# A change to a kernel

A Trainium2 kernel in raw Bass for eight cores. Each change is traced through the code before it is run; then its result is given, and at the end why.

## The inputs

From the reference program:

~~~python
D_MODEL = 1024
BATCH = 8
SEQ = 2048
DEPTH = 1
DEC_BATCH = 128
DEC_SEQ = 1
GLA_HEADS = 4
GLA_DK = 128
GLA_DV = 256
GLA_RANK = 16
GLA_TAU = 16.0
HGRN_HEADS = 8
HGRN_EXPAND = 128
HGRN_DV = 128
CHUNK = 64
DEEPNORM_ALPHA = (2.0 * DEPTH) ** 0.25
DEEPNORM_BETA = (8.0 * DEPTH) ** -0.25
NORM_EPS = 1e-5
GLA_K = GLA_HEADS * GLA_DK
GLA_V = GLA_HEADS * GLA_DV
HGRN_K = HGRN_HEADS * HGRN_EXPAND
HGRN_V = HGRN_HEADS * HGRN_DV
SPLITS = (GLA_K, GLA_K, GLA_V, GLA_V, GLA_RANK, HGRN_K, HGRN_K, HGRN_V, HGRN_V, D_MODEL, D_MODEL)
IN_DIM = int(sum(SPLITS))
SPLIT_POINTS = [int(s) for s in np.cumsum(SPLITS)[:-1]]
def setup_inputs(seed: int = 0) -> dict:
    key = jax.random.key(seed)
    ks = jax.random.split(key, 16)
    f32 = jnp.float32
    nrm = lambda k, shape, s: (jax.random.normal(k, shape, f32) * s)
    return {
        "x_prompt": nrm(ks[0], (BATCH, SEQ, D_MODEL), 1.0),
        "x_sample": nrm(ks[1], (DEC_BATCH, DEC_SEQ, D_MODEL), 1.0),
        "state_gla": nrm(ks[2], (DEPTH, DEC_BATCH, GLA_HEADS, GLA_DK, GLA_DV), 1.0),
        "state_hgrn": nrm(ks[3], (DEPTH, DEC_BATCH, HGRN_HEADS, HGRN_EXPAND, HGRN_DV), 0.5),
        "w_in": nrm(ks[4], (DEPTH, D_MODEL, IN_DIM), D_MODEL ** -0.5),
        "w_gate_lr": nrm(ks[5], (DEPTH, GLA_RANK, GLA_K), GLA_RANK ** -0.5),
        "b_gate_lr": nrm(ks[6], (DEPTH, GLA_K), 0.1),
        "gla_norm_g": 1.0 + nrm(ks[7], (DEPTH, GLA_HEADS, GLA_DV), 0.02),
        "w_br_gla": nrm(ks[8], (DEPTH, GLA_V, D_MODEL), DEEPNORM_BETA * GLA_V ** -0.5),
        "hgrn_lb_param": nrm(ks[9], (DEPTH + 1, HGRN_K), 0.1),
        "hgrn_norm_g": 1.0 + nrm(ks[10], (DEPTH, HGRN_HEADS, HGRN_DV), 0.02),
        "w_br_hgrn": nrm(ks[11], (DEPTH, HGRN_V, D_MODEL), DEEPNORM_BETA * HGRN_V ** -0.5),
        "w_out": nrm(ks[12], (DEPTH, D_MODEL, D_MODEL), DEEPNORM_BETA * D_MODEL ** -0.5),
        "ln_g": 1.0 + nrm(ks[13], (DEPTH, D_MODEL), 0.02),
        "ln_b": nrm(ks[14], (DEPTH, D_MODEL), 0.02),
    }
~~~

## The kernel

This version passes the check below. Parts that the changes do not touch are left out, as marked.

~~~python
import numpy as np
import concourse.bass as bass
import concourse.mybir as mybir
from concourse.bass_utils import run_bass_kernel_spmd
F32 = mybir.dt.float32
BF16 = mybir.dt.bfloat16
AF = mybir.ActivationFunctionType
ALU = mybir.AluOpType
NCORES = 8
D = 1024
T = 2048
NS = 16
TT = T + NS
NBLK = 4
BLK = 512
GA_OFF = 3072
HQ_OFF = 3088
HF_OFF = HQ_OFF + 1024
HI_OFF = HQ_OFF + 2048
HR_OFF = HQ_OFF + 3072
MGA_OFF = HQ_OFF + 4096
MGB_OFF = MGA_OFF + 1024
ALPHA = 2.0 ** 0.25
EPS = 1e-5
QSC = 128.0 ** -0.5
class Sig:
    def __init__(self, nc, name, known):
        self.s = nc.alloc_semaphore(name)
        self.n = 0
        self.events = {}
        self.known = known.get(name)
    def up(self, *tag, by=1):
        self.n += by
        self.events[tag] = self.n
        return by
    def at(self, *tag):
        return 1 if self.known is None else self.known[tag]
# ... lines 38 to 51 left out
    def i(self, h):
        return self.s % 2 if self.gla else h
    def vs(self, h):
        return slice(0, 256) if self.gla else slice(h * 128, (h + 1) * 128)
class SBAlloc:
    def __init__(self, nc):
        self.nc = nc
        self.cur = (nc.sbuf_base + 63) // 64 * 64
        self.top = nc.sbuf_top
    def alloc(self, name, shape, dtype):
        size = 2 if dtype == BF16 else 4
        for s in shape[1:]:
            size *= s
        size = (size + 63) // 64 * 64
        assert self.cur + size <= self.top, (name, self.cur, size, self.top)
        t = self.nc.alloc_sbuf_tensor_at(name, list(shape), dtype, offset=self.cur)
        self.cur += size
        return t
def build_program(known):
    nc = bass.Bass("TRN2", target_bir_lowering=False)
    dt_in = lambda n, s: nc.dram_tensor(n, list(s), F32, kind="ExternalInput").ap()
    dt_out = lambda n, s: nc.dram_tensor(n, list(s), F32, kind="ExternalOutput").ap()
# ... lines 74 to 91 left out
    R = nc.alloc_psum_tensor("R", [128, 2048], F32)
    O = nc.alloc_psum_tensor("O", [128, 1024], F32)
    X = nc.alloc_psum_tensor("X", [128, 1024], F32)
    sb = SBAlloc(nc)
# ... lines 96 to 99 left out
    ident_b = sb.alloc("identb", [128, 128], BF16)
    U4 = sb.alloc("U4", [128, 4, 128], BF16)
# ... lines 102 to 128 left out
    region2 = sb.cur
    sq = [sb.alloc(f"sq{i}", [128, 512], F32) for i in range(2)]
    g = [sb.alloc(f"g{i}", [128, 512], F32) for i in range(2)]
    region3 = sb.cur
    sb.cur = region
    wga = sb.alloc("wga", [128, 8, 16], BF16)
    wlr = sb.alloc("wlr", [16, 512], BF16)
    gaT = sb.alloc("gaT", [16, TT], BF16)
    assert sb.cur <= region2 + 4096
    sb.cur = region3
    Eb = [sb.alloc(f"Eb{i}", [128, 4, 128], F32) for i in range(2)]
    keT = [sb.alloc(f"keT{i}", [128, 4, 128], BF16) for i in range(2)]
    QI = [sb.alloc(f"QI{i}", [128, 4, 256], BF16) for i in range(2)]
    ATb = [sb.alloc(f"ATb{i}", [128, 4, 128], BF16) for i in range(2)]
    kd = [sb.alloc(f"kd{i}", [128, 4, 128], BF16) for i in range(2)]
    vbf = [sb.alloc(f"vbf{i}", [128, 4, 256], BF16) for i in range(2)]
    G = [sb.alloc(f"G{i}", [128, 2, 512], F32) for i in range(2)]
    P = sb.alloc("P", [128, 4, 256], F32)
    Sbf = [sb.alloc(f"Sbf{i}", [128, 4, 256], BF16) for i in range(2)]
    sqr = sb.alloc("sqr", [128, 2, 512], BF16)
    rst = sb.alloc("rst", [128, 2, 512], F32)
    EbL = [[sb.alloc(f"EbL{i}{h}", [128, 4], F32) for h in range(2)] for i in range(4)]
    fin = sb.alloc("fin", [128, 256], F32)
    S0 = [sb.alloc(f"S0{i}", [128, 4, 256], F32) for i in range(2)]
    S0b = sb.alloc("S0b", [128, 4, 256], BF16)
# ... lines 154 to 156 left out
    sb.cur = region
# ... lines 158 to 171 left out
    sb.cur = (nc.sbuf_base + 63) // 64 * 64 + 8 * TT * 2 + 16 * TT * 2
    xt = [sb.alloc(f"xt{i}", [128, D], F32) for i in range(8)]
    sigs = {}
    def sig(name):
        sigs[name] = Sig(nc, name, known)
        return sigs[name]
    steps = [Step(s) for s in range(32)]
    NSTEP = 32
    ntile = T // 128 + 1
    tb = [0, 413, 826, 1239, 1652, TT]
    items = [(dc, b) for dc in range(2) for b in range(3)] + [(0, 3), (1, 3), (0, 4), (1, 4)]
    items += [(dc, b) for dc in range(2, 8) for b in range(5)]
    last_of = [max(k for k, it in enumerate(items) if it[0] == dc) for dc in range(8)]
    ld_c = sig("ld_c")
    ld_lbp, ld_wga, ld_wlr, ld_gc = sig("ld_lbp"), sig("ld_wga"), sig("ld_wlr"), sig("ld_gc")
    ld_x = [sig(f"ld_x{b}") for b in range(5)]
    ld_w = [[sig(f"ld_w{i}_{j}") for j in range(4)] for i in range(2)]
    ld_S0 = [sig(f"ld_S0{i}") for i in range(2)]
    st_S0 = [sig(f"st_S0{i}") for i in range(2)]
    ld_kr, ld_vr = sig("ld_kr"), sig("ld_vr")
    st_fin = sig("st_fin")
    ld_fw = [sig(f"ld_fw{i}") for i in range(4)]
    ld_wo, ld_lng, ld_lnb = sig("ld_wo"), sig("ld_lng"), sig("ld_lnb")
    ld_xt = [sig(f"ld_xt{i}") for i in range(8)]
    st_y = [sig(f"st_y{i}") for i in range(8)]
    const_pool, const_dve, lb_act = sig("const_pool"), sig("const_dve"), sig("lb_act")
    fill_done, mm1_done, u_done = sig("fill_done"), sig("mm1_done"), sig("u_done")
    o_done, ssq_done, smp_done = sig("o_done"), sig("ssq_done"), sig("smp_done")
    f1_done, f2_done = sig("f1_done"), sig("f2_done")
    ga_act, silu_act, gate_act = sig("ga_act"), sig("silu_act"), sig("gate_act")
    sq_act, rstd_act, s_act = sig("sq_act"), sig("rstd_act"), sig("s_act")
    th_act, norm_act, warm_act = sig("th_act"), sig("norm_act"), sig("warm_act")
    mask_dve, kd_dve, st_dve = sig("mask_dve"), sig("kd_dve"), sig("st_dve")
    v_dve, scan_dve, ke_dve = sig("v_dve"), sig("scan_dve"), sig("ke_dve")
    qe_dve, on_dve, s_dve = sig("qe_dve"), sig("on_dve"), sig("s_dve")
    s0_dve, so_dve, son_dve = sig("s0_dve"), sig("so_dve"), sig("son_dve")
    mrg_dve, z_dve, ln_dve = sig("mrg_dve"), sig("z_dve"), sig("ln_dve")
    ebl_pool, qe_pool, conv_pool = sig("ebl_pool"), sig("qe_pool"), sig("conv_pool")
    t1_pool, s0b_pool, fin_pool = sig("t1_pool"), sig("s0b_pool"), sig("fin_pool")
    mt_pool, y_pool = sig("mt_pool"), sig("y_pool")
    ring = []
    bank_of = {}
    def group_step(k):
        return 4 * (k // 4) + 2 + k % 4
    def sp_program(e):
        e.dma_start(out=negb[:], in_=bgl_d).then_inc(ld_c.s, ld_c.up(by=16))
        e.dma_start(out=lbp[:], in_=lbp_d).then_inc(ld_lbp.s, ld_lbp.up(by=16))
        e.dma_start(out=gcol[:], in_=ng_d).then_inc(ld_gc.s, ld_gc.up(by=16))
        e.wait_ge(fill_done.s, fill_done.at("v", 0, 0))
        for k in range(2):
            sp_load(e, k)
        sp_rows(e, 0)
        for k in range(32):
            sl = k % 2
            e.wait_ge(s0_dve.s, s0_dve.at(k, 3))
            e.dma_start(out=s1_d[k // 4, :, 4 * (k % 4):4 * (k % 4) + 4, :], in_=S0[sl][:]).then_inc(
                st_S0[sl].s, st_S0[sl].up(k, by=16))
            if k + 1 < 32:
                sp_rows(e, k + 1)
            if k % 4 == 2:
                u = k // 4
                e.wait_ge(fin_pool.s, fin_pool.at(u, 0 if u < 4 else 1))
                e.dma_start(out=pf_d[u], in_=fin[:]).then_inc(st_fin.s, st_fin.up(u, by=16))
            if k + 2 < 32:
                e.wait_ge(st_S0[sl].s, st_S0[sl].at(k))
                e.wait_ge(s0b_pool.s, s0b_pool.at(k))
                sp_load(e, k + 2)
        e.wait_ge(st_fin.s, st_fin.at(7))
        for i in range(2):
            e.wait_ge(st_S0[i].s, st_S0[i].at(30 + i))
        e.wait_ge(son_dve.s, son_dve.at(7, 1))
        e.wait_ge(smp_done.s, smp_done.at("ro", 31))
        e.wait_ge(on_dve.s, on_dve.at(31, 1))
        e.dma_start(out=lng[:], in_=lng_d).then_inc(ld_lng.s, ld_lng.up(by=16))
        e.dma_start(out=lnb[:], in_=lnb_d).then_inc(ld_lnb.s, ld_lnb.up(by=16))
        e.wait_ge(f1_done.s, f1_done.at(last_of[5], 3))
        for ti in range(4):
            sp_x(e, ti)
        e.wait_ge(f1_done.s, f1_done.at(len(items) - 1, 3))
        for ti in range(4, 7):
            sp_x(e, ti)
        for ti in range(ntile):
            if ti + 7 < ntile:
                sp_x(e, ti + 7)
            r0 = ti * 128
            m = min(128, TT - r0)
            e.wait_ge(y_pool.s, y_pool.at(ti))
            e.dma_start(out=y_d[r0:r0 + m, :], in_=xt[ti % 8][0:m, :]).then_inc(
                st_y[ti % 8].s, st_y[ti % 8].up(ti, by=16))
        for i in range(8):
            e.wait_ge(st_y[i].s, st_y[i].at(ntile - 1 - (ntile - 1 - i) % 8))
    def sp_load(e, k):
        e.dma_start(out=S0[k % 2][:], in_=s0_d[k // 4, :, 4 * (k % 4):4 * (k % 4) + 4, :]).then_inc(
            ld_S0[k % 2].s, ld_S0[k % 2].up(k, by=16))
    def sp_rows(e, k):
        u, r = k // 4, 4 * (k % 4)
        p = u % 2
        nk = 128 if u < 4 else 256
        if k > 0:
            e.wait_ge(smp_done.s, smp_done.at("out", k - 1, 1))
        e.wait_ge(s_dve.s, s_dve.at("kt", u))
        e.dma_start(out=krow[:, :, 0:nk], in_=s_kt[p][r:r + 4, 0:nk]).then_inc(ld_kr.s, ld_kr.up(k, by=16))
        e.dma_start(out=vrow[:], in_=s_v[p][r:r + 4, :]).then_inc(ld_vr.s, ld_vr.up(k, by=16))
    def sp_x(e, ti):
        r0 = ti * 128
        m = min(128, TT - r0)
        if ti >= 8:
            e.wait_ge(st_y[ti % 8].s, st_y[ti % 8].at(ti - 8))
        e.dma_start(out=xt[ti % 8][0:m, :], in_=xtok_d[r0:r0 + m, :]).then_inc(
            ld_xt[ti % 8].s, ld_xt[ti % 8].up(ti, by=16))
    def pool_program(e):
        e.dma_start(out=wga[:].rearrange("p c t -> p (c t)"), in_=wga_d).then_inc(ld_wga.s, ld_wga.up(by=16))
        e.dma_start(out=wlr[:], in_=wlr_d).then_inc(ld_wlr.s, ld_wlr.up(by=16))
        e.dma_start(out=xT[:, :, 0:BLK], in_=xb_d[0].rearrange("p (c t) -> p c t", c=8)).then_inc(
            ld_x[0].s, ld_x[0].up(by=16))
# ... lines 287 to 293 left out
        e.memset(ident_f[:], 1.0).then_inc(const_pool.s, const_pool.up("i1"))
        e.memset(U4[:], 1.0).then_inc(const_pool.s, const_pool.up("u1"))
        e.memset(msk[:], 1.0).then_inc(const_pool.s, const_pool.up("m1"))
        e.memset(ones_g[:], 1.0 / 256.0).then_inc(const_pool.s, const_pool.up("og"))
# ... lines 298 to 302 left out
        e.affine_select(out=U4[:], in_=U4[:], pattern=[[0, 4], [1, 128]], compare_op=ALU.is_ge, fill=0.0,
                        base=0, channel_multiplier=-1).then_inc(const_pool.s, const_pool.up("U4"))
        e.wait_ge(const_pool.s, const_pool.at("m1"))
        e.memset(msk[:, :, 0:1], 0.0).then_inc(const_pool.s, const_pool.up("msk"))
        pool_ebl(e, steps[0], 0)
        for s in range(NSTEP + 1):
# ... lines 309 to 327 left out
                if s + 1 < 16:
                    pool_ebl(e, steps[s + 1], 0)
                pool_samples(e, s)
            elif st is not None:
                pool_samples(e, s)
                for h in range(2):
                    pool_ebl(e, st, h)
                    e.wait_ge(gate_act.s, gate_act.at(s, h, "E"))
                    if p is not None and s > 16:
                        e.wait_ge(o_done.s, o_done.at(s - 1, h))
                    elif s == 16:
                        e.wait_ge(o_done.s, o_done.at(s - 1, 1))
                    e.tensor_tensor(QI[h][:, :, 0:128], sq[h][:].rearrange("p (c t) -> p c t", t=128), Eb[h][:],
                                    op=ALU.mult).then_inc(qe_pool.s, qe_pool.up(s, h))
            else:
                pool_copy(e, 30)
            if p is not None and st is not None:
                pool_t1(e, p)
        for k, (dc, b) in enumerate(items):
            t0, n = tb[b], tb[b + 1] - tb[b]
            if k == 2:
                pool_copy(e, 31)
                pool_t1(e, steps[31])
                e.wait_ge(on_dve.s, on_dve.at(31, 1))
            e.wait_ge(mrg_dve.s, mrg_dve.at(k, 1))
# ... lines 353 to 370 left out
    def pool_t1(e, p):
        for j in range(2):
            e.wait_ge(rstd_act.s, rstd_act.at(p.s, "r"))
            e.tensor_tensor(G[p.w2][:, j, :], G[p.w2][:, j, :], rst[:, 0 if p.gla else j, :], op=ALU.mult).then_inc(
                t1_pool.s, t1_pool.up(p.s, j))
    def pool_weights(e, u, j):
        src = wg_d[u] if u < 4 else wh_d[u - 4]
        e.dma_start(out=wu[u % 2][:, j * 2048:(j + 1) * 2048], in_=src[:, j * 2048:(j + 1) * 2048]).then_inc(
            ld_w[u % 2][j].s, ld_w[u % 2][j].up(u, by=16))
    def pool_fw(e, dc):
        i = dc % 4
        e.dma_start(out=wu[i // 2][:, (i % 2) * 4096:(i % 2 + 1) * 4096], in_=fw_d[dc]).then_inc(
            ld_fw[i].s, ld_fw[i].up(dc, by=16))
    def pool_ebl(e, st, h):
        e.wait_ge(gate_act.s, gate_act.at(st.s, h, "E"))
        e.tensor_copy(EbL[st.s % 4][h][:], Eb[st.i(h)][:, :, 127]).then_inc(ebl_pool.s, ebl_pool.up(st.s, h))
    def pool_conv(e, p, h):
        ebl = EbL[p.s % 4][h]
        e.wait_ge(ebl_pool.s, ebl_pool.at(p.s, h))
        e.wait_ge(st_dve.s, st_dve.at(p.s, h, 3))
        for j in (range(2) if p.gla else (h,)):
            vs = slice(j * 128, (j + 1) * 128)
            e.tensor_tensor(Sbf[p.w2][:, :, vs], P[:, :, vs], ebl[:].unsqueeze(2).broadcast_to([128, 4, 128]),
                            op=ALU.mult).then_inc(conv_pool.s, conv_pool.up(p.s, j))
        if p.b == 3:
            vs = p.vs(h)
            if p.u > 0:
                e.wait_ge(st_fin.s, st_fin.at(p.u - 1))
            e.tensor_tensor(fin[:, vs], P[:, 3, vs], ebl[:, 3:4].broadcast_to([128, p.dv]), op=ALU.mult).then_inc(
                fin_pool.s, fin_pool.up(p.u, h))
    def pool_samples(e, s):
        for k in range(32):
            if group_step(k) == s:
                pool_copy(e, k)
    def pool_copy(e, k):
        e.wait_ge(s0_dve.s, s0_dve.at(k, 3))
        if k > 0:
            e.wait_ge(smp_done.s, smp_done.at("ro", k - 1))
        e.tensor_copy(S0b[:], S0[k % 2][:]).then_inc(s0b_pool.s, s0b_pool.up(k))
    def pe_bank(e, key, reader, *tag):
        n = len(ring)
        if n >= 4:
            before, before_tag = ring[n - 4]
            e.wait_ge(before.s, before.at(*before_tag))
        ring.append((reader, tag))
        bank_of[key] = R[:, n % 4 * 512:(n % 4 + 1) * 512]
        return bank_of[key]
    def pe_pair(e, key, reader, *tag):
        if len(ring) % 2:
            ring.append(ring[-4])
        n = len(ring)
        for i in range(2):
            if n >= 4:
                before, before_tag = ring[n - 4 + i]
                e.wait_ge(before.s, before.at(*before_tag))
        ring.extend([(reader, tag)] * 2)
        bank_of[key] = R[:, n % 4 * 512:(n % 4 + 2) * 512].rearrange("p (c t) -> p c t", t=256)
        return bank_of[key]
    def pe_program(e):
        e.wait_ge(ld_x[0].s, ld_x[0].at())
        e.wait_ge(ld_wga.s, ld_wga.at())
        pe_ga(e, 0)
        e.wait_ge(ld_wlr.s, ld_wlr.at())
        pe_a(e, steps[0])
        e.wait_ge(const_pool.s, const_pool.at("oh"))
        e.wait_ge(const_dve.s, const_dve.at("qi", 1))
        for s in range(NSTEP):
            st = steps[s]
            p = steps[s - 1] if s > 0 else None
            if st.gla:
                pe_gla(e, st, p)
            else:
                pe_hgrn(e, st, p)
        pe_merge(e)
        pe_final(e)
    def pe_gla(e, st, p):
        s = st.s
        pe_fm(e, st, "q", 0)
# ... lines 449 to 499 left out
    def pe_ga(e, b):
        n = BLK if b < 4 else NS
        bank = pe_bank(e, ("ga", b), ga_act, b)
        for c in range(8):
            mm = e.matmul(bank[0:16, 0:n], lhsT=wga[:, c, :], rhs=xT[:, c, b * BLK:b * BLK + n], start=(c == 0),
                          stop=(c == 7))
        mm.then_inc(fill_done.s, fill_done.up("ga", b))
    def pe_a(e, st):
        bank = pe_bank(e, ("a", st.s), gate_act, st.s, 0, "x")
        e.wait_ge(ga_act.s, ga_act.at(st.b))
        e.matmul(bank, lhsT=wlr[:, st.u * 128:(st.u + 1) * 128], rhs=gaT[:, st.t0:st.t0 + BLK], start=True,
                 stop=True).then_inc(fill_done.s, fill_done.up("a", st.s))
    def pe_wait_weights(e, st, base):
        if st.b == 0:
            e.wait_ge(ld_w[st.slot][base // 2048].s, ld_w[st.slot][base // 2048].at(st.u))
    def pe_fm(e, st, name, h):
# ... lines 516 to 527 left out
        bank = pe_bank(e, (name, st.s, h), reader, *tag)
        for c in range(8):
            col = base + c * width + h * 128
            mm = e.matmul(bank, lhsT=wu[st.slot][:, col:col + 128], rhs=xT[:, c, st.t0:st.t0 + BLK], start=(c == 0),
                          stop=(c == 7))
        mm.then_inc(fill_done.s, fill_done.up(name, st.s, h))
    def pe_v(e, st, i):
        if i == 0:
            pe_wait_weights(e, st, st.wv)
        bank = pe_bank(e, ("v", st.s, i), v_dve, st.s, i)
        for j in range(2):
            for c in range(8):
                t0 = st.t0 + (2 * i + j) * 128
                mm = e.matmul(bank[:, j * 256:(j + 1) * 256], lhsT=xT[:, c, t0:t0 + 128],
                              rhs=wu[st.slot][:, st.wv + c * 256:st.wv + (c + 1) * 256], start=(c == 0), stop=(c == 7))
        mm.then_inc(fill_done.s, fill_done.up("v", st.s, i))
    def pe_mm1(e, p, h):
        i = p.i(h)
        e.wait_ge(ke_dve.s, ke_dve.at(p.s, h))
        if p.gla:
            e.wait_ge(qe_dve.s, qe_dve.at(p.s, 0))
        else:
            e.wait_ge(qe_pool.s, qe_pool.at(p.s, h))
        bank = pe_pair(e, ("m", p.s, h), kd_dve, p.s, h)
        for c in range(4):
            mm = e.matmul(bank[:, c, :], lhsT=keT[i][:, c, :], rhs=QI[i][:, c, :], start=True, stop=True)
        mm.then_inc(mm1_done.s, mm1_done.up(p.s, h))
    def pe_update(e, p, h):
        i = p.i(h)
        vs = p.vs(h)
        e.wait_ge(kd_dve.s, kd_dve.at(p.s, h))
        if h == 0:
            e.wait_ge(v_dve.s, v_dve.at(p.s, 1))
            if p.s > 0:
                e.wait_ge(rstd_act.s, rstd_act.at(p.s - 1, "ln"))
        for c in range(4):
            x0 = c * 256 if p.gla else h * 512 + c * 128
            e.matmul(X[:, x0:x0 + p.dv], lhsT=kd[i][:, c, :], rhs=vbf[p.w2][:, c, vs], start=True, stop=True).then_inc(
                u_done.s, u_done.up(p.s, h, c))
    def pe_output(e, p, h):
        i = p.i(h)
        e.wait_ge(mask_dve.s, mask_dve.at(p.s, h))
        for j in (range(2) if p.gla else (h,)):
            e.wait_ge(conv_pool.s, conv_pool.at(p.s, j))
            if p.s > 0:
                e.wait_ge(on_dve.s, on_dve.at(p.s - 1, j))
            for c in range(4):
                out = O[:, j * 512 + c * 128:j * 512 + (c + 1) * 128]
                first = p.b == 0 and c == 0
                mm = e.matmul(out, lhsT=vbf[p.w2][:, c, j * 128:(j + 1) * 128], rhs=ATb[i][:, c, :], start=True,
                              stop=first)
                if not first:
                    prev = Sbf[1 - p.w2][:, 3, j * 128:(j + 1) * 128] if c == 0 else Sbf[p.w2][:, c - 1,
                                                                                               j * 128:(j + 1) * 128]
                    mm = e.matmul(out, lhsT=prev, rhs=QI[i][:, c, 0:128], start=False, stop=True)
            mm.then_inc(o_done.s, o_done.up(p.s, j))
    def pe_ssq(e, p):
        e.wait_ge(sq_act.s, sq_act.at(p.s, 0))
        if p.gla:
            e.matmul(X[:, 0:512], lhsT=ones_g[:], rhs=sqr[:, 0, :], start=True, stop=False)
            mm = e.matmul(X[:, 0:512], lhsT=ones_g[:], rhs=sqr[:, 1, :], start=False, stop=True)
        else:
            e.matmul(X[:, 0:512], lhsT=ones_h[:], rhs=sqr[:, 0, :], start=True, stop=True)
            e.wait_ge(sq_act.s, sq_act.at(p.s, 1))
            mm = e.matmul(X[:, 512:1024], lhsT=ones_h[:], rhs=sqr[:, 1, :], start=True, stop=True)
        mm.then_inc(ssq_done.s, ssq_done.up(p.s))
    def pe_early(e, s):
        for k in range(32):
            if group_step(k) == s - 1:
                pe_readout(e, k)
    def pe_mid(e, s):
        st = steps[s]
        for k in range(32):
            if group_step(k) == s:
                pe_outer(e, k)
        if st.b == 0:
            pe_sample(e, st.u)
    def pe_late(e, s):
        if s % 4 == 1:
            pe_keys(e, s // 4)
        if s % 4 == 2 and s >= 6:
            pe_sample_ssq(e, (s - 6) // 4)
    def pe_sample(e, u):
        st = steps[4 * u]
        bank = pe_bank(e, ("smp", u), s_dve, "v", u)
# ... lines 613 to 630 left out
        for c in range(8):
            mm = e.matmul(bank[0:NS, 256:512], lhsT=xT[:, c, T:TT], rhs=w[:, st.wv + c * 256:st.wv + (c + 1) * 256],
                          start=(c == 0), stop=(c == 7))
        mm.then_inc(smp_done.s, smp_done.up("p", u))
    def pe_keys(e, u):
        p = u % 2
        e.wait_ge(s_dve.s, s_dve.at("kb", u))
        bank = pe_bank(e, ("kt", u), s_dve, "kt", u)
        for h in range(1 if u < 4 else 2):
            mm = e.matmul(bank[0:NS, h * 128:(h + 1) * 128], lhsT=s_kb[p][:, h, :], rhs=ident_b[:], start=True,
                          stop=True)
        mm.then_inc(smp_done.s, smp_done.up("kt", u))
    def pe_outer(e, k):
        u = k // 4
        e.wait_ge(ld_kr.s, ld_kr.at(k))
        e.wait_ge(ld_vr.s, ld_vr.at(k))
        for i in range(2):
            bank = pe_bank(e, ("out", k, i), s0_dve, k, 2 * i + 1)
            for j in range(2):
# ... lines 650 to 653 left out
                else:
                    for h in range(2):
                        hs = slice(h * 128, (h + 1) * 128)
                        mm = e.matmul(bank[:, j * 256 + h * 128:j * 256 + (h + 1) * 128], lhsT=krow[:, n, hs],
                                      rhs=vrow[:, n, hs], start=True, stop=True)
            mm.then_inc(smp_done.s, smp_done.up("out", k, i))
    def pe_readout(e, k):
        u = k // 4
        p = u % 2
        e.wait_ge(s0b_pool.s, s0b_pool.at(k))
        bank = pe_bank(e, ("ro", k), so_dve, k)
        for n in range(4):
            for j in range(2):
                q = 4 * (k % 4) + n
                mm = e.matmul(bank[:, j * 4 + n:j * 4 + n + 1], lhsT=S0b[:, n, j * 128:(j + 1) * 128],
                              rhs=s_qb[p][:, 0 if u < 4 else j, q:q + 1], start=True, stop=True)
        mm.then_inc(smp_done.s, smp_done.up("ro", k))
    def pe_sample_ssq(e, u):
        e.wait_ge(s_act.s, s_act.at("sq", u))
        bank = pe_bank(e, ("ssq", u), s_act, "ln", u)
        if u < 4:
            e.matmul(bank[:, 0:NS], lhsT=ones_g[:], rhs=s_sq[:, 0, :], start=True, stop=False)
            mm = e.matmul(bank[:, 0:NS], lhsT=ones_g[:], rhs=s_sq[:, 1, :], start=False, stop=True)
        else:
            mm = e.matmul(bank[:, 0:2 * NS], lhsT=ones_h[:], rhs=s_sq[:].rearrange("p j t -> p (j t)"), start=True,
                          stop=True)
        mm.then_inc(smp_done.s, smp_done.up("ssq", u))
    def pe_merge(e):
        p = steps[31]
        for k, (dc, b) in enumerate(items):
# ... lines 684 to 686 left out
            for i in range(4):
# ... lines 688 to 714 left out
                for c in range(8):
# ... lines 716 to 719 left out
                    mm = e.matmul(bank[:, 0:n], lhsT=w[:, w0 + c * 128:w0 + (c + 1) * 128], rhs=rhs, start=(c == 0),
                                  stop=(c == 7))
                mm.then_inc(f1_done.s, f1_done.up(k, i))
    def pe_final(e):
        e.wait_ge(ld_wo.s, ld_wo.at())
        for ti in range(ntile):
# ... lines 726 to 731 left out
            for hh in range(2):
                for c in range(8):
                    mm = e.matmul(bank[0:m, hh * 512:(hh + 1) * 512], lhsT=mT[:, c, r0:r0 + m],
                                  rhs=wo[:, c, hh * 512:(hh + 1) * 512], start=(c == 0), stop=(c == 7))
            mm.then_inc(f2_done.s, f2_done.up(ti))
    def act_program(e):
        e.wait_ge(const_dve.s, const_dve.at("lbdiff"))
        e.activation(out=c0[:], in_=c2[:], func=AF.Tanh, scale=0.5).then_inc(lb_act.s, lb_act.up("th"))
        e.wait_ge(const_dve.s, const_dve.at("lb"))
# ... lines 741 to 800 left out
        for ti in range(ntile):
# ... lines 802 to 807 left out
            e.activation(out=sqj[0:m, :], in_=x[0:m, :], func=AF.Square, bias=nm[ti % 4][0:m, :],
                         accum_out=vs2[ti % 4][0:m, :]).then_inc(norm_act.s, norm_act.up(ti, "sq"))
            e.wait_ge(norm_act.s, norm_act.at(ti, "sq"))
            e.activation(out=r[0:m, 0:1], in_=vs2[ti % 4][0:m, :], func=AF.Ln, scale=1.0 / D,
                         bias=eps2[0:m, :]).then_inc(norm_act.s, norm_act.up(ti, "ln"))
# ... lines 813 to 818 left out
    def act_normed(e, ti):
        m = min(128, TT - ti * 128)
        x, r = xt[ti % 8], rs2[ti % 4]
        e.wait_ge(ln_dve.s, ln_dve.at(ti, "shift"))
        e.activation(out=x[0:m, :], in_=x[0:m, :], func=AF.Identity, scale=r[0:m, 0:1], bias=r[0:m, 1:2]).then_inc(
            norm_act.s, norm_act.up(ti, "x"))
    def act_ga(e, b):
        t0, n = (b * BLK, BLK) if b < 4 else (T, NS)
        e.wait_ge(fill_done.s, fill_done.at("ga", b))
        e.activation(out=gaT[:, t0:t0 + n], in_=bank_of["ga", b][0:16, 0:n], func=AF.Copy).then_inc(
            ga_act.s, ga_act.up(b))
    def act_silu_r(e, st, j):
        e.wait_ge(fill_done.s, fill_done.at("r", st.s, j))
        if st.s >= 2:
            e.wait_ge(on_dve.s, on_dve.at(st.s - 2, j))
        e.activation(out=G[st.w2][:, j, :], in_=bank_of["r", st.s, j], func=AF.Silu).then_inc(
            silu_act.s, silu_act.up(st.s, "r", j))
    def act_gla_gate(e, st):
# ... lines 837 to 839 left out
        if s >= 2:
            e.wait_ge(ke_dve.s, ke_dve.at(s - 2, 0))
        e.activation(out=g[i][:], in_=bank_of["a", s], func=AF.Exp, scale=-1.0, bias=negb[:, st.u:st.u + 1]).then_inc(
            gate_act.s, gate_act.up(s, 0, "x"))
        e.wait_ge(gate_act.s, gate_act.at(s, 0, "x"))
# ... lines 845 to 853 left out
    def act_squares(e, p):
        e.wait_ge(o_done.s, o_done.at(p.s, 1))
        e.activation(out=sqr[:].rearrange("p j t -> p (j t)"), in_=O[:], func=AF.Square).then_inc(
            sq_act.s, sq_act.up(p.s, 0))
    def act_square(e, p, h):
        e.wait_ge(o_done.s, o_done.at(p.s, h))
        e.activation(out=sqr[:, h, :], in_=O[:, h * 512:(h + 1) * 512], func=AF.Square).then_inc(
            sq_act.s, sq_act.up(p.s, h))
    def act_rstd(e, p):
        n = 512 if p.gla else 1024
        r = rst[:].rearrange("p j t -> p (j t)")[:, 0:n]
        e.wait_ge(ssq_done.s, ssq_done.at(p.s))
        if p.s > 0:
            e.wait_ge(t1_pool.s, t1_pool.at(p.s - 1, 1))
        e.activation(out=r, in_=X[:, 0:n], func=AF.Ln, scale=1.0, bias=eps_t[:]).then_inc(
            rstd_act.s, rstd_act.up(p.s, "ln"))
        e.wait_ge(rstd_act.s, rstd_act.at(p.s, "ln"))
        e.activation(out=r, in_=r, func=AF.Exp, scale=-0.5).then_inc(rstd_act.s, rstd_act.up(p.s, "r"))
# ... lines 872 to 885 left out
    def act_sample_square(e, u):
        e.wait_ge(so_dve.s, so_dve.at(4 * u + 3))
        e.activation(out=s_sq[:], in_=so[u % 2][:], func=AF.Square).then_inc(s_act.s, s_act.up("sq", u))
    def act_sample_second(e, s):
        if s % 4 == 1:
# ... lines 891 to 912 left out
    def act_sample_rstd(e, u):
        n = 1 if u < 4 else 2
        e.wait_ge(smp_done.s, smp_done.at("ssq", u))
        if u > 0:
            e.wait_ge(s_dve.s, s_dve.at("t", u - 1))
        e.activation(out=s_rs[:, 0:n, :].rearrange("p j t -> p (j t)"), in_=bank_of["ssq", u][:, 0:n * NS],
                     func=AF.Ln, scale=1.0, bias=eps_t[:]).then_inc(s_act.s, s_act.up("ln", u))
        e.wait_ge(s_act.s, s_act.at("ln", u))
        e.activation(out=s_rs[:, 0:n, :], in_=s_rs[:, 0:n, :], func=AF.Exp, scale=-0.5).then_inc(
            s_act.s, s_act.up("r", u))
    def act_merge(e):
        p = steps[31]
        e.wait_ge(ke_dve.s, ke_dve.at(31, 1))
        e.wait_ge(qe_pool.s, qe_pool.at(31, 1))
        for k, (dc, b) in enumerate(items):
# ... lines 928 to 944 left out
    def dve_program(e):
        e.memset(eps_t[:], EPS).then_inc(const_dve.s, const_dve.up("eps"))
        e.memset(one_t[:], 1.0).then_inc(const_dve.s, const_dve.up("one"))
        e.memset(eps2[:], EPS / (ALPHA * ALPHA)).then_inc(const_dve.s, const_dve.up("eps2"))
        e.wait_ge(ld_c.s, ld_c.at())
        e.tensor_scalar(negb[:], negb[:], -1.0, None, op0=ALU.mult).then_inc(const_dve.s, const_dve.up("negb"))
        e.wait_ge(ld_lbp.s, ld_lbp.at())
        e.tensor_tensor(c2[:], lbp[:, 0:8], lbp[:, 8:16], op=ALU.subtract).then_inc(
            const_dve.s, const_dve.up("lbdiff"))
        e.wait_ge(lb_act.s, lb_act.at("th"))
        e.tensor_scalar(c1[:], c0[:], -0.25, 0.25, op0=ALU.mult, op1=ALU.add).then_inc(
            const_dve.s, const_dve.up("c1"))
        e.tensor_scalar(nc1[:], c0[:], 0.25, -0.25, op0=ALU.mult, op1=ALU.add).then_inc(
            const_dve.s, const_dve.up("nc1"))
        e.tensor_scalar(c2[:], c0[:], 0.25, 0.75, op0=ALU.mult, op1=ALU.add).then_inc(
            const_dve.s, const_dve.up("lb"))
        e.wait_ge(const_pool.s, const_pool.at("ident"))
        e.tensor_copy(ident_b[:], ident_f[:]).then_inc(const_dve.s, const_dve.up("identb"))
        e.wait_ge(const_dve.s, const_dve.at("identb"))
        for i in range(2):
            e.tensor_copy(QI[i][:, :, 128:256], ident_b[:].unsqueeze(1).broadcast_to([128, 4, 128])).then_inc(
                const_dve.s, const_dve.up("qi", i))
        e.wait_ge(const_pool.s, const_pool.at("msk"))
        e.wait_ge(ld_gc.s, ld_gc.at())
        dve_scan(e, steps[0], 0)
        for s in range(NSTEP):
            st = steps[s]
            p = steps[s - 1] if s > 0 else None
            pp = steps[s - 2] if s > 1 else None
            if st.gla:
                dve_gla_query(e, st)
            if p is not None:
                dve_masked(e, p, 0)
            if st.gla:
# ... lines 979 to 994 left out
            else:
# ... lines 996 to 999 left out
                for h in range(p.nh):
                    dve_state(e, p, h)
                dve_on(e, pp, 1)
                dve_mid(e, s)
                dve_small(e, s)
                dve_scan(e, st, 0)
                dve_v(e, st, 0)
                dve_scan(e, st, 1)
                dve_late(e, s)
                dve_v(e, st, 1)
                for h in range(2):
                    e.wait_ge(gate_act.s, gate_act.at(s, h, "I"))
                    e.scalar_tensor_tensor(keT[h][:].rearrange("p c t -> p (c t)"), th[h][:], 1.0, g[h][:], op0=ALU.add,
                                           op1=ALU.mult).then_inc(ke_dve.s, ke_dve.up(s, h))
            if s % 4 == 2 and s >= 6:
                dve_sample_on(e, (s - 6) // 4)
        dve_merge(e)
        dve_final(e)
    def dve_gla_query(e, st):
        s, i = st.s, st.i(0)
        e.wait_ge(fill_done.s, fill_done.at("q", s, 0))
        e.wait_ge(gate_act.s, gate_act.at(s, 0, "E"))
        e.scalar_tensor_tensor(QI[i][:, :, 0:128], bank_of["q", s, 0].rearrange("p (c t) -> p c t", t=128), QSC,
                               Eb[i][:], op0=ALU.mult, op1=ALU.mult).then_inc(qe_dve.s, qe_dve.up(s, 0))
    def dve_gla_key(e, st):
        s, i = st.s, st.i(0)
        e.wait_ge(fill_done.s, fill_done.at("k", s, 0))
        e.wait_ge(gate_act.s, gate_act.at(s, 0, "I"))
        e.tensor_tensor(keT[i][:].rearrange("p c t -> p (c t)"), bank_of["k", s, 0], g[i][:], op=ALU.mult).then_inc(
            ke_dve.s, ke_dve.up(s, 0))
    def dve_masked(e, p, h):
        i = p.i(h)
        e.wait_ge(mm1_done.s, mm1_done.at(p.s, h))
        m = bank_of["m", p.s, h]
        e.tensor_tensor(ATb[i][:], m[:, :, 0:128], U4[:], op=ALU.mult).then_inc(mask_dve.s, mask_dve.up(p.s, h))
        e.tensor_copy(kd[i][:], m[:, :, 128:256]).then_inc(kd_dve.s, kd_dve.up(p.s, h))
    def dve_state(e, p, h):
        vs = p.vs(h)
        e.wait_ge(ebl_pool.s, ebl_pool.at(p.s, h))
        for c in range(4):
            x0 = c * 256 if p.gla else h * 512 + c * 128
            add = X[:, x0:x0 + p.dv]
            e.wait_ge(u_done.s, u_done.at(p.s, h, c // 2 * 2 + 1 if p.gla else 3))
            if c == 0 and p.b == 0:
                e.tensor_copy(P[:, 0, vs], add).then_inc(st_dve.s, st_dve.up(p.s, h, 0))
                continue
            if c > 0:
                e.wait_ge(st_dve.s, st_dve.at(p.s, h, c - 1))
                decay = EbL[p.s % 4][h][:, c - 1:c]
            else:
                e.wait_ge(st_dve.s, st_dve.at(p.s - 1, h, 3))
                decay = EbL[(p.s - 1) % 4][h][:, 3:4]
            e.scalar_tensor_tensor(P[:, c, vs], P[:, (c + 3) % 4, vs], decay, add, op0=ALU.mult,
                                   op1=ALU.add).then_inc(st_dve.s, st_dve.up(p.s, h, c))
    def dve_scan(e, st, h):
        i = st.i(h)
        e.wait_ge(gate_act.s, gate_act.at(st.s, h, "ln"))
        e.tensor_tensor_scan(g[i][:], msk[:].rearrange("p c t -> p (c t)"), g[i][:], 0.0, op0=ALU.mult,
                             op1=ALU.add).then_inc(scan_dve.s, scan_dve.up(st.s, h))
    def dve_v(e, st, i):
        e.wait_ge(fill_done.s, fill_done.at("v", st.s, i))
        e.tensor_copy(vbf[st.w2][:, 2 * i:2 * i + 2, :].rearrange("p c t -> p (c t)"),
                      bank_of["v", st.s, i]).then_inc(v_dve.s, v_dve.up(st.s, i))
    def dve_on(e, p, j):
        vc = p.vc0 + j
        e.wait_ge(t1_pool.s, t1_pool.at(p.s, j))
        e.scalar_tensor_tensor(onT[:, vc, p.t0:p.t0 + BLK], O[:, j * 512:(j + 1) * 512], gcol[:, vc:vc + 1],
                               G[p.w2][:, j, :], op0=ALU.mult, op1=ALU.mult).then_inc(on_dve.s, on_dve.up(p.s, j))
    def dve_early(e, s):
        for k in range(32):
            if group_step(k) == s - 1:
                dve_readout(e, k)
    def dve_mid(e, s):
        for k in range(32):
            if group_step(k) == s:
                dve_update(e, k)
        if s % 4 == 0:
            u = s // 4
            raw = sraw[u % 2]
            n = 80 if u < 4 else 96
            e.wait_ge(smp_done.s, smp_done.at("p", u))
            e.tensor_copy(raw[:, 0:n], bank_of["smp", u][:, 0:n]).then_inc(s_dve.s, s_dve.up("raw", u))
            e.tensor_copy(s_v[u % 2][:], bank_of["smp", u][0:NS, 256:512]).then_inc(s_dve.s, s_dve.up("v", u))
    def dve_small(e, s):
        if s % 4 != 1:
# ... lines 1085 to 1087 left out
        if u < 4:
            e.wait_ge(s_dve.s, s_dve.at("raw", u))
            e.tensor_scalar(qb[:, 0, :], raw[:, 48:64], QSC, None, op0=ALU.mult).then_inc(
                s_dve.s, s_dve.up("qb", u))
            e.tensor_copy(kb[:, 0, :], raw[:, 64:80]).then_inc(s_dve.s, s_dve.up("kb", u))
        else:
            e.wait_ge(s_act.s, s_act.at("silu", u))
            e.tensor_copy(qb[:].rearrange("p j t -> p (j t)"), raw[:, 32:64]).then_inc(s_dve.s, s_dve.up("qb", u))
            for h in range(2):
                hd = 2 * (u - 4) + h
                e.tensor_scalar(kb[:, h, :], raw[:, h * NS:(h + 1) * NS], c1[:, hd:hd + 1], c1[:, hd:hd + 1],
                                op0=ALU.mult, op1=ALU.add).then_inc(
                    s_dve.s, s_dve.up("kb", u) if h == 1 else s_dve.up("kb0", u))
    def dve_late(e, s):
        if s % 4 != 1:
            return
        u = s // 4
        nk = 128 if u < 4 else 256
        e.wait_ge(smp_done.s, smp_done.at("kt", u))
        e.tensor_copy(s_kt[u % 2][:, 0:nk], bank_of["kt", u][0:NS, 0:nk]).then_inc(s_dve.s, s_dve.up("kt", u))
    def dve_update(e, k):
        u = k // 4
        S = S0[k % 2]
# ... lines 1111 to 1125 left out
    def dve_readout(e, k):
        u = k // 4
        r = 4 * (k % 4)
        e.wait_ge(smp_done.s, smp_done.at("ro", k))
        e.tensor_copy(so[u % 2][:, :, r:r + 4],
                      bank_of["ro", k][:, 0:8].rearrange("p (j n) -> p j n", n=4)).then_inc(so_dve.s, so_dve.up(k))
    def dve_sample_on(e, u):
        raw, o = sraw[u % 2], so[u % 2]
# ... lines 1134 to 1138 left out
        for j in range(2):
            sl = slice(r0 + j * NS, r0 + (j + 1) * NS)
            e.tensor_tensor(s_t[:, j, :], raw[:, sl], s_rs[:, 0 if u < 4 else j, :], op=ALU.mult).then_inc(
                s_dve.s, s_dve.up("t", u) if j == 1 else s_dve.up("t0", u))
        e.wait_ge(s_dve.s, s_dve.at("t", u))
        for j in range(2):
            e.scalar_tensor_tensor(onT[:, vc0 + j, T:TT], o[:, j, :], gcol[:, vc0 + j:vc0 + j + 1], s_t[:, j, :],
                                   op0=ALU.mult, op1=ALU.mult).then_inc(son_dve.s, son_dve.up(u, j))
    def dve_merge(e):
        p = steps[31]
# ... lines 1149 to 1155 left out
        for k, (dc, b) in enumerate(items):
# ... lines 1157 to 1170 left out
            e.scalar_tensor_tensor(m1[k % 2][:, 0:n], tha[k % 2][:, 0:n], 1.0, bank_of["mg", k, 2][:, 0:n], op0=ALU.add,
                                   op1=ALU.mult).then_inc(mrg_dve.s, mrg_dve.up(k, 0))
            e.wait_ge(f1_done.s, f1_done.at(k, 3))
            e.wait_ge(th_act.s, th_act.at(k, 1))
            e.scalar_tensor_tensor(thb[k % 2][:, 0:n], thb[k % 2][:, 0:n], 1.0, bank_of["mg", k, 3][:, 0:n], op0=ALU.add,
                                   op1=ALU.mult).then_inc(mrg_dve.s, mrg_dve.up(k, 1))
    def dve_final(e):
        e.wait_ge(ld_lng.s, ld_lng.at())
        for ti in range(ntile):
# ... lines 1180 to 1186 left out
            e.wait_ge(z_dve.s, z_dve.at(ti))
            e.tensor_scalar(nm[q][0:m, :], zs[q][0:m, :], -1.0 / D, None, op0=ALU.mult).then_inc(
                ln_dve.s, ln_dve.up(ti, "mean"))
            if ti > 1:
# ... lines 1191 to 1196 left out
    def dve_shift(e, ti):
        m = min(128, TT - ti * 128)
        r = rs2[ti % 4]
        e.wait_ge(norm_act.s, norm_act.at(ti, "rstd"))
        e.tensor_tensor(r[0:m, 1:2], nm[ti % 4][0:m, :], r[0:m, 0:1], op=ALU.mult).then_inc(
            ln_dve.s, ln_dve.up(ti, "shift"))
    def dve_scaled(e, ti):
        m = min(128, TT - ti * 128)
        x = xt[ti % 8]
        e.wait_ge(norm_act.s, norm_act.at(ti, "x"))
        e.tensor_tensor(x[0:m, :], x[0:m, :], lng[0:m, :], op=ALU.mult).then_inc(ln_dve.s, ln_dve.up(ti, "g"))
    with nc.Block() as block:
        @block.tensor
        def _(e):
            pe_program(e)
        @block.sync
        def _(e):
            sp_program(e)
        @block.gpsimd
        def _(e):
            pool_program(e)
        @block.scalar
        def _(e):
            act_program(e)
        @block.vector
        def _(e):
            dve_program(e)
    return nc, {name: s.events for name, s in sigs.items()}
def build_nc():
    _, known = build_program({})
    return build_program(known)[0]
_NC_CACHE = {}
# ... lines 1229 to 1237 left out
    def part(w, lo, n):
        return w[:, lo:lo + n].reshape(8, 128, n).transpose(1, 0, 2).reshape(128, 8 * n)
# ... lines 1240 to 1283 left out
~~~

## The check

Each version is built for the chip and then run in the instruction-level simulator with its race detector on. The run must end, and the outputs must be finite and agree with the reference within bounds. A version can fail by a data race, a semaphore race, a deadlock, NaN or inf, wrong values, a read of memory that it has not written, or a refusal by the build. The simulator fills memory that was never written with NaN and refuses most reads of bytes that still belong to an earlier tile.

## Change 1, to the kernel above

~~~diff
--- before.py
+++ after.py
@@ -138,7 +138,7 @@
     sb.cur = region3
     Eb = [sb.alloc(f"Eb{i}", [128, 4, 128], F32) for i in range(2)]
     keT = [sb.alloc(f"keT{i}", [128, 4, 128], BF16) for i in range(2)]
-    QI = [sb.alloc(f"QI{i}", [128, 4, 256], BF16) for i in range(2)]
+    QI = [sb.alloc(f"QI{i}", [128, 4, 128], BF16) for i in range(2)]
     ATb = [sb.alloc(f"ATb{i}", [128, 4, 128], BF16) for i in range(2)]
     kd = [sb.alloc(f"kd{i}", [128, 4, 128], BF16) for i in range(2)]
     vbf = [sb.alloc(f"vbf{i}", [128, 4, 256], BF16) for i in range(2)]
@@ -190,6 +190,7 @@
     st_S0 = [sig(f"st_S0{i}") for i in range(2)]
     ld_kr, ld_vr = sig("ld_kr"), sig("ld_vr")
     st_fin = sig("st_fin")
+    kd_dma = [sig(f"kd_dma{i}") for i in range(2)]
     ld_fw = [sig(f"ld_fw{i}") for i in range(4)]
     ld_wo, ld_lng, ld_lnb = sig("ld_wo"), sig("ld_lng"), sig("ld_lnb")
     ld_xt = [sig(f"ld_xt{i}") for i in range(8)]
@@ -201,7 +202,7 @@
     ga_act, silu_act, gate_act = sig("ga_act"), sig("silu_act"), sig("gate_act")
     sq_act, rstd_act, s_act = sig("sq_act"), sig("rstd_act"), sig("s_act")
     th_act, norm_act, warm_act = sig("th_act"), sig("norm_act"), sig("warm_act")
-    mask_dve, kd_dve, st_dve = sig("mask_dve"), sig("kd_dve"), sig("st_dve")
+    mask_dve, st_dve = sig("mask_dve"), sig("st_dve")
     v_dve, scan_dve, ke_dve = sig("v_dve"), sig("scan_dve"), sig("ke_dve")
     qe_dve, on_dve, s_dve = sig("qe_dve"), sig("on_dve"), sig("s_dve")
     s0_dve, so_dve, son_dve = sig("s0_dve"), sig("so_dve"), sig("son_dve")
@@ -220,8 +221,14 @@
         e.wait_ge(fill_done.s, fill_done.at("v", 0, 0))
         for k in range(2):
             sp_load(e, k)
-        sp_rows(e, 0)
-        for k in range(32):
+        for s in range(34):
+            if s < 16:
+                sp_keys(e, steps[s], 0)
+            if s == 1:
+                sp_rows(e, 0)
+            k = s - 2
+            if k < 0:
+                continue
             sl = k % 2
             e.wait_ge(s0_dve.s, s0_dve.at(k, 3))
             e.dma_start(out=s1_d[k // 4, :, 4 * (k % 4):4 * (k % 4) + 4, :], in_=S0[sl][:]).then_inc(
@@ -236,6 +243,9 @@
                 e.wait_ge(st_S0[sl].s, st_S0[sl].at(k))
                 e.wait_ge(s0b_pool.s, s0b_pool.at(k))
                 sp_load(e, k + 2)
+            if 16 <= s < 32:
+                for h in range(2):
+                    sp_keys(e, steps[s], h)
         e.wait_ge(st_fin.s, st_fin.at(7))
         for i in range(2):
             e.wait_ge(st_S0[i].s, st_S0[i].at(30 + i))
@@ -260,6 +270,18 @@
                 st_y[ti % 8].s, st_y[ti % 8].up(ti, by=16))
         for i in range(8):
             e.wait_ge(st_y[i].s, st_y[i].at(ntile - 1 - (ntile - 1 - i) % 8))
+    def sp_keys(e, st, h):
+        s, i = st.s, st.i(h)
+        e.wait_ge(ke_dve.s, ke_dve.at(s, h))
+        last = s - 2 if s < 17 else s - 1
+        if last >= 0 and s < 17 and not (s == 16 and h == 1):
+            e.wait_ge(u_done.s, u_done.at(last, 0, 3))
+        elif s == 16:
+            e.wait_ge(u_done.s, u_done.at(15, 0, 3))
+        elif s > 16:
+            e.wait_ge(u_done.s, u_done.at(last, h, 3))
+        e.dma_start_transpose(out=kd[i][:], in_=keT[i][:].rearrange("p c t -> p (c t)")).then_inc(
+            kd_dma[i].s, kd_dma[i].up(s, h, by=16))
     def sp_load(e, k):
         e.dma_start(out=S0[k % 2][:], in_=s0_d[k // 4, :, 4 * (k % 4):4 * (k % 4) + 4, :]).then_inc(
             ld_S0[k % 2].s, ld_S0[k % 2].up(k, by=16))
@@ -337,7 +359,7 @@
                         e.wait_ge(o_done.s, o_done.at(s - 1, h))
                     elif s == 16:
                         e.wait_ge(o_done.s, o_done.at(s - 1, 1))
-                    e.tensor_tensor(QI[h][:, :, 0:128], sq[h][:].rearrange("p (c t) -> p c t", t=128), Eb[h][:],
+                    e.tensor_tensor(QI[h][:], sq[h][:].rearrange("p (c t) -> p c t", t=128), Eb[h][:],
                                     op=ALU.mult).then_inc(qe_pool.s, qe_pool.up(s, h))
             else:
                 pool_copy(e, 30)
@@ -415,17 +437,6 @@
         ring.append((reader, tag))
         bank_of[key] = R[:, n % 4 * 512:(n % 4 + 1) * 512]
         return bank_of[key]
-    def pe_pair(e, key, reader, *tag):
-        if len(ring) % 2:
-            ring.append(ring[-4])
-        n = len(ring)
-        for i in range(2):
-            if n >= 4:
-                before, before_tag = ring[n - 4 + i]
-                e.wait_ge(before.s, before.at(*before_tag))
-        ring.extend([(reader, tag)] * 2)
-        bank_of[key] = R[:, n % 4 * 512:(n % 4 + 2) * 512].rearrange("p (c t) -> p c t", t=256)
-        return bank_of[key]
     def pe_program(e):
         e.wait_ge(ld_x[0].s, ld_x[0].at())
         e.wait_ge(ld_wga.s, ld_wga.at())
@@ -433,7 +444,7 @@
         e.wait_ge(ld_wlr.s, ld_wlr.at())
         pe_a(e, steps[0])
         e.wait_ge(const_pool.s, const_pool.at("oh"))
-        e.wait_ge(const_dve.s, const_dve.at("qi", 1))
+        e.wait_ge(const_dve.s, const_dve.at("identb"))
         for s in range(NSTEP):
             st = steps[s]
             p = steps[s - 1] if s > 0 else None
@@ -548,14 +559,15 @@
             e.wait_ge(qe_dve.s, qe_dve.at(p.s, 0))
         else:
             e.wait_ge(qe_pool.s, qe_pool.at(p.s, h))
-        bank = pe_pair(e, ("m", p.s, h), kd_dve, p.s, h)
+        bank = pe_bank(e, ("m", p.s, h), mask_dve, p.s, h)
         for c in range(4):
-            mm = e.matmul(bank[:, c, :], lhsT=keT[i][:, c, :], rhs=QI[i][:, c, :], start=True, stop=True)
+            mm = e.matmul(bank[:, c * 128:(c + 1) * 128], lhsT=keT[i][:, c, :], rhs=QI[i][:, c, :], start=True,
+                          stop=True)
         mm.then_inc(mm1_done.s, mm1_done.up(p.s, h))
     def pe_update(e, p, h):
         i = p.i(h)
         vs = p.vs(h)
-        e.wait_ge(kd_dve.s, kd_dve.at(p.s, h))
+        e.wait_ge(kd_dma[i].s, kd_dma[i].at(p.s, h))
         if h == 0:
             e.wait_ge(v_dve.s, v_dve.at(p.s, 1))
             if p.s > 0:
@@ -579,7 +591,7 @@
                 if not first:
                     prev = Sbf[1 - p.w2][:, 3, j * 128:(j + 1) * 128] if c == 0 else Sbf[p.w2][:, c - 1,
                                                                                                j * 128:(j + 1) * 128]
-                    mm = e.matmul(out, lhsT=prev, rhs=QI[i][:, c, 0:128], start=False, stop=True)
+                    mm = e.matmul(out, lhsT=prev, rhs=QI[i][:, c, :], start=False, stop=True)
             mm.then_inc(o_done.s, o_done.up(p.s, j))
     def pe_ssq(e, p):
         e.wait_ge(sq_act.s, sq_act.at(p.s, 0))
@@ -960,10 +972,6 @@
             const_dve.s, const_dve.up("lb"))
         e.wait_ge(const_pool.s, const_pool.at("ident"))
         e.tensor_copy(ident_b[:], ident_f[:]).then_inc(const_dve.s, const_dve.up("identb"))
-        e.wait_ge(const_dve.s, const_dve.at("identb"))
-        for i in range(2):
-            e.tensor_copy(QI[i][:, :, 128:256], ident_b[:].unsqueeze(1).broadcast_to([128, 4, 128])).then_inc(
-                const_dve.s, const_dve.up("qi", i))
         e.wait_ge(const_pool.s, const_pool.at("msk"))
         e.wait_ge(ld_gc.s, ld_gc.at())
         dve_scan(e, steps[0], 0)
@@ -1009,6 +1017,10 @@
                 dve_v(e, st, 1)
                 for h in range(2):
                     e.wait_ge(gate_act.s, gate_act.at(s, h, "I"))
+                    if s > 16:
+                        e.wait_ge(kd_dma[h].s, kd_dma[h].at(s - 1, h))
+                    else:
+                        e.wait_ge(kd_dma[h].s, kd_dma[h].at(14 + h, 0))
                     e.scalar_tensor_tensor(keT[h][:].rearrange("p c t -> p (c t)"), th[h][:], 1.0, g[h][:], op0=ALU.add,
                                            op1=ALU.mult).then_inc(ke_dve.s, ke_dve.up(s, h))
             if s % 4 == 2 and s >= 6:
@@ -1019,20 +1031,21 @@
         s, i = st.s, st.i(0)
         e.wait_ge(fill_done.s, fill_done.at("q", s, 0))
         e.wait_ge(gate_act.s, gate_act.at(s, 0, "E"))
-        e.scalar_tensor_tensor(QI[i][:, :, 0:128], bank_of["q", s, 0].rearrange("p (c t) -> p c t", t=128), QSC,
+        e.scalar_tensor_tensor(QI[i][:], bank_of["q", s, 0].rearrange("p (c t) -> p c t", t=128), QSC,
                                Eb[i][:], op0=ALU.mult, op1=ALU.mult).then_inc(qe_dve.s, qe_dve.up(s, 0))
     def dve_gla_key(e, st):
         s, i = st.s, st.i(0)
         e.wait_ge(fill_done.s, fill_done.at("k", s, 0))
         e.wait_ge(gate_act.s, gate_act.at(s, 0, "I"))
+        if s >= 2:
+            e.wait_ge(kd_dma[i].s, kd_dma[i].at(s - 2, 0))
         e.tensor_tensor(keT[i][:].rearrange("p c t -> p (c t)"), bank_of["k", s, 0], g[i][:], op=ALU.mult).then_inc(
             ke_dve.s, ke_dve.up(s, 0))
     def dve_masked(e, p, h):
         i = p.i(h)
         e.wait_ge(mm1_done.s, mm1_done.at(p.s, h))
-        m = bank_of["m", p.s, h]
-        e.tensor_tensor(ATb[i][:], m[:, :, 0:128], U4[:], op=ALU.mult).then_inc(mask_dve.s, mask_dve.up(p.s, h))
-        e.tensor_copy(kd[i][:], m[:, :, 128:256]).then_inc(kd_dve.s, kd_dve.up(p.s, h))
+        m = bank_of["m", p.s, h].rearrange("p (c t) -> p c t", t=128)
+        e.tensor_tensor(ATb[i][:], m, U4[:], op=ALU.mult).then_inc(mask_dve.s, mask_dve.up(p.s, h))
     def dve_state(e, p, h):
         vs = p.vs(h)
         e.wait_ge(ebl_pool.s, ebl_pool.at(p.s, h))
~~~

### Trace

1. Hunks in order.
 - `QI` shrinks from [128,4,256] to [128,4,128] BF16, so everything allocated after it in that run moves down 2048 bytes per partition.
 - `kd_dma[0..1]` is added and `kd_dve` removed.
 - `sp_program` loops s = 0..33 with k = s-2. `sp_keys` comes first for s < 16 and last for 16..31, and `sp_rows(e, 0)` moves to s == 1.
 - `sp_keys` is new: an SP transpose DMA from `keT[i]` to `kd[i]`.
 - Pool writes the whole of `QI[h]`.
 - `pe_pair` goes. `pe_mm1` uses one R bank with reader `mask_dve`.
 - PE's start waits for "identb" instead of "qi".
 - `pe_update` waits for `kd_dma`, and `pe_output` reads the smaller `QI`.
 - DVE drops the identity fill of `QI`, adds `kd_dma` waits before `keT` writes, and drops the `kd` copy.

2. Transpose operands. The source is `keT[i]` as [128, 512] bf16; the destination is `kd[i]` as [128, 4, 128] bf16. `pe_update` needs kd[t, c, dk] = keT[dk, c, t], which is the block-by-block transpose of 512 columns into four 128-row blocks, in the c-major order that the destination shape gives. The Trainium skill's DMA page requires an HWDGE issuer, an SBUF destination, a 2-byte dtype, a partition count that is a multiple of 16 and 32-byte alignment. SP, SBUF, BF16, 128 and the 64-byte rounding in `SBAlloc` meet these. It does not say how the builder maps a 3-D destination. The shapes have equal element counts and only one natural mapping. The old values were bf16 times identity, so the copy is exact either way.

3. Do two transposing streams overlap? The same page says transposes from different streams corrupt each other. Every printed transpose is issued by `sp_keys`, on SP. Pool's printed DMAs are plain loads. There is one stream.

4. `kd` written while PE still reads it? GLA, s = 2: i = 0, and the wait is `u_done.at(0, 0, 3)`, the last matmul reading `kd[0]`. s = 15: `u_done.at(13, 0, 3)`, slot 1. s = 16: h = 0 gives last = 14 and `u_done.at(14,0,3)`, slot 0; h = 1 falls to the `elif` with `u_done.at(15,0,3)`, slot 1. s = 17: last = 16, `u_done.at(16, h, 3)`. s = 31: `u_done.at(30, h, 3)`. The slot's last reader is named in each case.

5. `keT` overwritten while the DMA reads it? `dve_gla_key` at s waits for `kd_dma[i].at(s - 2, 0)`. HGRN at s = 16 waits for `kd_dma[h].at(14 + h, 0)`, whose tags (14,0) and (15,0) sit on semaphores 0 and 1. From s = 17 it waits for (s-1, h) on `kd_dma[h]`. PE's reads of `keT` stay covered by `dve_masked`'s `mm1_done` waits as before. The DMA reads after `ke_dve.at(s, h)`.

6. Can one `kd_dma` wait be met by two different DMAs? Values rise by 16: `kd_dma[0]` is 16 after s = 0, 32 after s = 2, 128 after s = 14, 144 after (16,0). A following DMA on a semaphore needs `u_done` of the previous user, and PE passed its `kd_dma` wait before that matmul. It also needs `ke_dve(s,h)`, and DVE waited for the previous value just before producing it. At most one DMA per semaphore is in flight and no waiter is left behind.

7. Does SP's longer sequence close a cycle? `group_step(k)` is 4*(k//4)+2+k%4 = k+2, so k = s-2 pairs SP trip s with engine step s.
 - Trip 0 waits for `ke_dve(0,0)` only. Trip 1 waits for `ke_dve(1,0)`, then `sp_rows(0)` waits for "kt" 0 from `dve_late` at step 1; `pe_outer(0)` runs at step 2.
 - Trip 2: `ke_dve(2,0)` and `u_done(0,0,3)`, then `s0_dve(0,3)`, `out(0,1)`, `s0b_pool(0)`, all step 2.
 - Trip s < 16: `kd` for step s goes out once trip s-1 ends, and trip s-1 waits on step s-1 events. PE uses it at step s+1 in `pe_update`. Pool's copy at step s-1 also sits behind `pool_ebl(steps[s], 0)`, a gate for step s; that gate chain does not wait for `kd_dma(s)`.
 - Trip 4u+4 waits for `fin_pool(u, ...)`: conv of step 4u+3, then `st_dve`, `u_done`, and `kd_dma(4u+3)`, issued on the trip before. For u = 3 that is trip 15's key; for u = 4 it is the end of trip 19.
 - HGRN trip s: `s0_dve(s-2,3)` comes from `dve_mid`, which precedes the `keT` writes in DVE's step. `sp_rows(s-1)` may wait for "kt" from `dve_late`, also before them. Then the keys go out. DVE's `kd_dma(s-1, h)` wait needs only trip s-1.
 - Trip 31 issues the last keys; trips 32 and 33 do k = 30, 31 as before.
 No edge points forward.

8. Bank ring. One 512-column fp32 bank holds four 128-column products, each `start=True`, and nothing accumulates between them. `dve_masked` is the only printed reader and its `mask_dve` is the ring tag. With one entry instead of two plus padding, each four-back wait names a reader at least as old as before, so no tighter wait arises. `mask_dve` comes before where `kd_dve` used to be, so PE is not delayed.

9. Removed waits. `kd_dve` in `pe_update` also implied that DVE had masked this step. `pe_output` has its own `mask_dve` wait. X's reuse is guarded by `rstd_act(p.s-1, "ln")`, and `pe_ssq` runs through `sq_act`, `o_done`, `conv_pool` and `st_dve`. "qi" guarded only QI's identity half, now read by nobody printed. "identb" still covers `pe_keys`' `ident_b`. `QI` is fully written by `dve_gla_query` or Pool before `pe_mm1`'s `qe_dve` or `qe_pool` wait.

10. The overlay. Merge-phase buffers start at `region` (left out) and share bytes with the loop buffers, which have moved 2 KiB from `ATb` onward. Could a merge write now land on live bytes? SP's loads of `lng`, `lnb` and `xt` come after `st_fin(7)`, `smp_done("ro", 31)`, `son_dve(7,1)` and `on_dve(31,1)`, when the loop is over. Pool waits for `on_dve(31,1)` at k == 2. `act_merge` waits for `ke_dve(31,1)` and `qe_pool(31,1)`, which cover readers of `g`, `sq` and `Eb`, allocated before `QI` and not moved. Lines 158–171 and the merge bodies are not printed, so the remaining placements cannot be settled. The new DMA read of `keT` at step 31 is another late access; `keT` does not move, and `pe_update(31)` completes only after that DMA.

11. Semaphore count rises by one net, to about 91. The loop's SBUF shrinks.

12. Weighing. Slots, tags, counts and SP's order close on printed lines. The riskiest new access is the transpose writing `kd[i]` while PE may still read it, closed by the `u_done` waits in `sp_keys`; reuse of its source is closed by the new `kd_dma` waits before both `keT` writers. What remains is the unprinted overlay after the 2 KiB shift (a race if it bites) and the builder's reading of the 3-D destination. The forecast is that the version should pass.

Verdict before the run: it passes the check (chance of passing: 77 in 100).

### Result

The version passed the check. It also gave the right result on a Trainium2 chip.

## Why change 1 passed

A near version deadlocked:

~~~text
DeadlockException: Deadlock detected!
simulate(): machine quiescent with 5 timeline(s) still parked — deadlock:
  Core 0: PE waits for SP, SP waits for DVE, DVE waits for PE.
  Core 0: PE is stuck at I-350 (EventSemaphore, just before kernel.py:576): kd_dma0 (Sem125) is 0 and must be >= 16. SP I-7105 (DmaTransposeAnt, kernel.py:282) would add 16, but comes 4 instructions after I-7101, where SP is stuck; 23 more instructions would add to it.
[cut]
~~~

From that version to this one:

~~~diff
--- before.py
+++ after.py
@@ -222,8 +222,9 @@
         for k in range(2):
             sp_load(e, k)
-        sp_rows(e, 0)
         for s in range(34):
             if s < 16:
                 sp_keys(e, steps[s], 0)
+            if s == 1:
+                sp_rows(e, 0)
             k = s - 2
             if k < 0:
~~~

The fragile place is SP's order at the start. SP runs its waits and DMAs in program order, and PE now needs SP for `kd`: `pe_update` waits for `kd_dma[i].at(p.s, h)`.

`sp_rows(e, 0)` waits for `s_dve.at("kt", 0)`. DVE raises that in `dve_late` at step 1, after `smp_done.at("kt", 0)` from PE's `pe_keys`.

The near version called `sp_rows(e, 0)` before any `sp_keys`. SP parked at I-7101. The message says that SP waits for DVE and that the transpose I-7105 comes four instructions later. The two row DMAs and the `ke_dve` wait lie between, so I-7101 is the `s_dve` wait of `sp_rows`. PE was stuck with `kd_dma0` at 0, needing 16. DVE waited for PE. Both `u_done` in `dve_state`, which the blocked `pe_update` itself raises, and `smp_done` in `dve_late` would fit. The message names the engine cycle but not DVE's wait, and neither PE's order in `pe_gla` nor DVE's in the GLA branch is printed.

Here the only wait in trip 0 before step 0's transpose is `ke_dve.at(0, 0)`, and `if s == 1:` puts the rows behind it. PE gets its 16, so "kt" can follow. The deciding rule, from the code, is that a transpose PE needs must not queue behind a wait that needs PE's later work. In the earlier kernel DVE copied `kd`, so PE's update did not need SP to produce it. A chip run of the near version: not run.

The trace in hindsight. Step 7 decided it: trip 0 waits for `ke_dve(0,0)` only and the rows come in trip 1, which is the order the near version lacked. Its PE order rested on the unprinted `pe_gla`.

Two details are false. Step 11, "to about 91": the printed signals number 91 before the change and 92 after. Step 7, trip 2, "all step 2": `u_done(0,0,3)` belongs to `p = steps[0]`, handled at step 1. Step 8's "at least as old as before" is too broad: where `pe_pair` padded with `ring.append(ring[-4])`, a later bank on the padded slot waited for a reader eight entries back, and without the padding it can name a newer one.

The pass and the correct chip result settle step 2's doubt about the 3-D transpose destination and show no harm from step 10's overlay shift, which rested on left-out lines. Step 3 also relied on the printed part of Pool's DMAs.

To carry over. When a DMA on an in-order queue takes over data that another engine used to produce, check every wait queued before its first issue for one that needs the consumer's later work.
